# A change to a kernel

A Trainium2 kernel in raw Bass. Each change is traced through the code before it is run; then its result is given, and at the end why.

## The inputs

From the reference program:

~~~python
D_MODEL = 1024
BATCH = 1
SEQ = 512
DEPTH = 2
DEC_BATCH = 8
DEC_SEQ = 1
PAST_LEN = 512
PAGE_SIZE = 128
N_A_LAYERS = DEPTH // 2
N_B_LAYERS = DEPTH - N_A_LAYERS
SSM_EXPAND = 2
SSM_WIDTH = SSM_EXPAND * D_MODEL
SSM_GROUP = 16
SSM_GROUPS = SSM_WIDTH // SSM_GROUP
SSM_STATE = 64
SSM_CHUNK = 128
DT_MIN = 0.001
DT_MAX = 0.1
HEAD_DIM = 64
N_HEADS = D_MODEL // HEAD_DIM
ATTN_WIDTH = N_HEADS * HEAD_DIM
DILATION_GROUPS = ((128, 1), (512, 4), (2048, 16))
N_GROUPS = len(DILATION_GROUPS)
MAX_WINDOW = max(w for w, _ in DILATION_GROUPS)
ALIBI_MAX_EXP = 8.0
RMS_EPS = 1e-6
NEG_INF = -1e30
kernel_name = 'yoco_s5_dilated_alibi_step'
~~~

The reference program's inputs, by name, type and shape:

~~~text
x_prompt: float32 [1, 512, 1024]
x_sample: float32 [8, 1, 1024]
state_s5_re: float32 [1, 8, 128, 64]
state_s5_im: float32 [1, 8, 128, 64]
cache_kv: float32 [8, 512, 2, 16, 64]
a_norm_pre: float32 [1, 1024]
a_w_in: float32 [1, 1024, 4096]
a_lam_re: float32 [1, 128, 64]
a_lam_im: float32 [1, 128, 64]
a_log_dt: float32 [1, 128]
a_b_re: float32 [1, 128, 64, 16]
a_b_im: float32 [1, 128, 64, 16]
a_c_re: float32 [1, 128, 16, 64]
a_c_im: float32 [1, 128, 16, 64]
a_d: float32 [1, 2048]
a_w_glu: float32 [1, 2048, 4096]
a_b_glu: float32 [1, 4096]
a_w_out: float32 [1, 2048, 1024]
a_norm_post: float32 [1, 1024]
kv_norm: float32 [1024]
w_kv: float32 [1024, 2048]
b_norm_pre: float32 [1, 1024]
b_w_in: float32 [1, 1024, 4096]
b_w_out: float32 [1, 1024, 1024]
b_norm_post: float32 [1, 1024]
~~~

## The kernel

This version passes the check below. Parts that the changes do not touch are left out, as marked.

~~~python
import math
from contextlib import ExitStack
import concourse.bass as bass
from concourse import mybir
F32 = mybir.dt.float32
F32R = mybir.dt.float32r
ALU = mybir.AluOpType
ACT = mybir.ActivationFunctionType
AX_X = mybir.AxisListType.X
P = 128
D = 1024
DT = D // P
W2 = 2048
WT = W2 // P
SEQ = 512
NS = 8
TOK = SEQ + NS
CUTS = ((0, 256), (256, TOK))
G = 128
NP = G // 2
CH = 16
ST = 64
# ... lines 23 to 32 stand in the diff
HD = 64
SLOPE = [[2.0 ** (-8.0 * (g * N_HEADS + h + 1) / 48) for h in range(N_HEADS)] for g in range(3)]
class Memory:
# ... lines 36 to 39 left out
    def at(self, name, shape, offset, dtype=F32):
        size = 4
        for n in shape[1:]:
            size *= n
        size = (size + 31) // 32 * 32
        assert self.base + offset + size <= self.end, (name, offset, size, self.end - self.base)
        return self.nc.alloc_sbuf_tensor_at(name, shape, dtype, offset=self.base + offset), offset + size
class Dense:
    def __init__(self, nc, mem, name, units, first):
        def sem(x):
            return nc.alloc_semaphore(f"{name}_{x}")
        self.nc = nc
        self.mem = mem
        self.units = units
        self.first = first
# ... lines 55 to 74 left out
    def load_first(self, sp, before=None, total=0):
# ... lines 76 to 82 left out
    def split_hi_first(self, act, before=None, total=0):
# ... lines 84 to 97 left out
    def products(self, a, s, xh, xl, k0, first, last, wait_block=None):
        nc, mem = self.nc, self.mem
        for k in range(8):
            if wait_block:
                wait_block(k0 + k)
            terms = ((mem.wh, xh), (mem.wh, xl), (mem.wl, xh))
            for i, (w, x) in enumerate(terms):
                for lo, hi in CUTS:
                    ins = nc.tensor.matmul(
                        mem.acc[a][:, 256 + lo:256 + hi], w[s][:, k, :], x[:, k0 + k, lo:hi],
                        start=first and k == 0 and i == 0, stop=last and k == 7 and i == 2)
        ins.then_inc(self.unit_read, 1)
    def first_tiles(self, pe, xh, xl, wait_block):
        nc, mem = self.nc, self.mem
# ... lines 112 to 132 left out
def columns(acc):
    return acc[:, 256:256 + TOK]
def blocks(w):
    return w.rearrange("(k p) m -> p k m", p=P)
def cols(i, n=P):
    return bass.ds(i * n, n)
def paired(eng, start, end, body):
    if start % 2:
        body(start, 1, start // 2)
        start += 1
    if end - start >= 4:
        with eng.Fori(start // 2, end // 2) as h:
            body(2 * h, 0, h)
            body(2 * h + 1, 1, h)
    else:
        for i in range(start, end // 2 * 2):
            body(i, i % 2, i // 2)
    if end % 2:
        body(end - 1, 0, end // 2)
def plan(nc):
    mem = Memory(nc)
    o = 0
    mem.ident, o = mem.at("ident", [P, P], o)
    mem.ones, o = mem.at("ones", [P, P], o)
    mem.vec, o = mem.at("vec", [P, NVEC], o)
    mem.cst, o = mem.at("cst", [P, 8], o)
    o = 2048
    mem.xT, o = mem.at("xT", [P, DT, TOK], o)
    mem.acth_at = o
    mem.acth, o = mem.at("act_hi", [P, WT, TOK], o, F32R)
    mem.actl_at = o
    mem.actl, o = mem.at("act_lo", [P, WT, TOK], o, F32R)
    mem.ring_at = o
    mem.raw, mem.wh, mem.wl = [], [], []
# ... lines 167 to 169 left out
    for s in range(2):
        t, o = mem.at(f"w_hi{s}", [P, 8, P], o, F32R)
        mem.wh.append(t)
        t, o = mem.at(f"w_lo{s}", [P, 8, P], o, F32R)
        mem.wl.append(t)
    mem.rest = o
# ... lines 176 to 189 stand in the diff
    crow, a = mem.at("crow", [P, 2, 8, P], mem.acth_at + DT * TOK * 4)
    h0row, a = mem.at("h0row", [NP, 2, NS, P], a)
    assert a <= mem.actl_at
    mem.norm_a = nm = Norm(nc, mem, "norm_a", mem.actl_at + DT * TOK * 4)
# ... lines 194 to 202 left out
    acc, aux = mem.acc, mem.aux
    w_in = blocks(ten["a_w_in"][0, :, :])
    mem.u_proj = dn = Dense(nc, mem, "u_proj", 1, [w_in[:, :, cols(n)] for n in range(2)])
    with ExitStack() as ctx:
        def sem(x):
            return nc.alloc_semaphore(f"setup_{x}")
        x_in, v_in, c_in, h_in, l_in, b_in = (sem(x) for x in ("x_in", "vec_in", "c_in", "h0_in", "lam_in", "b_in"))
        masks = sem("masks")
        full, free = sem("transposed"), sem("moved")
        rows = sem("rows")
# ... lines 213 to 217 left out
        def _(sp):
# ... lines 219 to 232 left out
            for ri, name in enumerate(("a_c_re", "a_c_im")):
                c = ten[name][0, :, :, :].rearrange("(c e) o p -> e c o p", e=2)
                for t in range(8):
                    for e in range(2):
                        sp.dma_start(crow[:, ri, t, 64 * e:64 * e + 64], c[e, 8 * t:8 * t + 8, :, :]).then_inc(c_in, 16)
            for ri, name in enumerate(("state_s5_re", "state_s5_im")):
                sp.dma_start(h0row[:, ri, :, :], ten[name][0, :, :, :].rearrange("s (c e) p -> c s (e p)", e=2)).then_inc(h_in, 16)
            for ri, name in enumerate(("a_b_re", "a_b_im")):
                b = ten[name][0, :, :, :].rearrange("(c e) p i -> e p c i", e=2)
                for e in range(2):
                    sp.dma_start(mem.Bt[64 * e:64 * e + 64, ri, :, :], b[e]).then_inc(b_in, 16)
            sp.wait_ge(b_in, 64)
        @block.gpsimd
        def _(pool):
# ... lines 247 to 253 stand in the diff
            dn.split_lo_first(pool)
        @block.tensor
        def _(pe):
            dn.start(pe)
            nm.start(pe)
            pe.wait_ge(masks, 3)
            pe.wait_ge(rows, 1)
# ... lines 261 to 264 left out
            for f in range(DT):
# ... lines 266 to 269 left out
                nc.tensor.transpose(acc[f % 2][:, SEQ:SEQ + NS], xsam[:, P * f:P * f + P],
                                    mem.ident[0:NS, 0:NS]).then_inc(full, 1)
# ... lines 272 to 310 left out
        def _(v):
            count = [0]
            def link(ins):
                count[0] += 1
                ins.then_inc(dve, 1)
                v.wait_ge(dve, count[0])
# ... lines 317 to 376 left out
            v.sem_inc(free, 8)
            v.wait_ge(full, 9)
            v.tensor_copy(mem.vec[:, :], aux[3][:, 0:NVEC]).then_inc(free, 1)
# ... lines 380 to 383 left out
            for r in range(4):
                v.wait_ge(full, 10 + r)
                pairs = slice(NP // 2 * (r % 2), NP // 2 * (r % 2) + NP // 2)
# ... lines 387 to 393 stand in the diff
            return nc.alloc_semaphore(f"{name}_{x}")
        self.nc, self.mem, self.name = nc, mem, name
        self.sq = []
# ... lines 397 to 403 left out
        self.root, at = mem.at(f"{name}_root", [P, TOK], at)
        self.rstd, at = mem.at(f"{name}_rstd", [P, TOK], at)
# ... lines 406 to 409 left out
    def start(self, pe):
        pe.sem_inc(self.summed, 2)
# ... lines 412 to 414 left out
    def add(self, pe, f, q, first=False, last=False):
        pe.wait_ge(self.squared, f + 1)
        for h, (lo, hi) in enumerate(CUTS):
# ... lines 418 to 422 left out
        for h, (lo, hi) in enumerate(CUTS):
# ... lines 424 to 430 left out
    def apply(self, v, gains, first, n0=0):
        mem = self.mem
        def low(f):
            v.wait_ge(self.act_hi, n0 + f + 1)
            v.tensor_tensor(mem.actl[:, first + f, :], self.tmp[f % 2][:, :],
                            mem.acth[:, first + f, :].bitcast(F32), ALU.subtract).then_inc(self.act_lo, 1)
# ... lines 437 to 445 left out
    def apply_tile(self, v, gains, first, f, n0):
        mem = self.mem
# ... lines 448 to 450 left out
        v.tensor_tensor(mem.actl[:, first + f, :], self.tmp[f % 2][:, :],
                        mem.acth[:, first + f, :].bitcast(F32), ALU.subtract).then_inc(self.act_lo, 1)
        v.wait_ge(self.act_lo, n0 + f + 1)
    def apply_tile_hi(self, act, first, f, n0):
        act.wait_ge(self.scaled, n0 + f + 1)
        act.activation(self.mem.acth[:, first + f, :], self.tmp[f % 2][:, :], ACT.Copy).then_inc(self.act_hi, 1)
    def apply_hi(self, act, first, n0=0):
        for f in range(DT):
            act.wait_ge(self.scaled, n0 + f + 1)
            act.activation(self.mem.acth[:, first + f, :], self.tmp[f % 2][:, :], ACT.Copy).then_inc(self.act_hi, 1)
NB = 8
BG = G // NB
BP = BG // 2
def states(nc, mem, ten, dram):
    U = []
    o = mem.p1_at
# ... lines 467 to 486 stand in the diff
    su_s = su[:, SEQ:TOK].rearrange("(g i) s -> i g s", i=CH)
    with ExitStack() as ctx:
        def sem(x):
            return nc.alloc_semaphore(f"states_{x}")
        dn = mem.u_proj
        mem.z_proj = nxt = Dense(nc, mem, "z_proj", 1, [w[:, :, W2 + P * n:W2 + P * n + P] for n in range(2)])
        zeroed = sem("zeroed")
        u_copied, u_stored = sem("u_copied"), sem("u_stored")
        chunks_stored = [sem("chunks_stored0"), sem("chunks_stored1")]
# ... lines 496 to 502 stand in the diff
        @block.sync
        def _(sp):
            def load(b):
                for i in range(2):
                    dn.load(sp, 2 * b + i, i, w[:, :, cols(2 * b + i)])
            def store_chunks(b, s, turn):
                sp.wait_ge(U_in[s], 160 * turn + 160)
                at = dram["u_chunks"][bass.ds(b, 1), :, :, :].rearrange("b p g n -> (b p) g n")
                sp.dma_start(at, U[s][:, :, 0:YC]).then_inc(chunks_stored[s], 16)
            def store_and_gather(b, s, turn):
                for i in range(2):
                    sp.wait_ge(u_copied, 2 * b + i + 1)
                    sp.dma_start(su[cols(2 * b + i), :], ust[i][:, :]).then_inc(u_stored, 16)
# ... lines 516 to 518 left out
                for j in range(L):
                    sp.dma_start(U[s][CH * j:CH * j + CH, :, 0:NC], su_p[j, :, cols(b, BG), :]).then_inc(U_in[s], 16)
# ... lines 521 to 523 left out
            for s in range(2):
                sp.sem_inc(chunks_stored[s], 16)
            sp.wait_ge(zeroed, 2)
# ... lines 527 to 537 left out
            for s in range(2):
                sp.wait_ge(chunks_stored[s], 16 * (NB // 2) + 16)
        @block.gpsimd
        def _(pool):
# ... lines 542 to 547 stand in the diff
        def _(act):
            def copy_u(m, i, b):
                dn.wait_tile(act, m)
                act.wait_ge(u_stored, 32 * b + 32)
                act.activation(ust[i][:, :], columns(mem.acc[i]), ACT.Copy).then_inc(u_copied, 1)
                act.wait_ge(u_copied, m + 1)
                act.sem_inc(dn.acc_free[i], 1)
            def copy_tab(b):
                for r in range(4):
                    act.wait_ge(tr_full, 4 * b + r + 1)
# ... lines 558 to 574 stand in the diff
                    copy_u(2 * b - 2 + i, i, b - 1)
                    dn.split_hi(act, 2 * b + i, i, b)
# ... lines 577 to 583 stand in the diff
                copy_u(WT - 2 + i, i, NB - 1)
# ... lines 585 to 591 stand in the diff
            v.sem_inc(mul_done, 1)
            v.memset(skip[:, 0:P - CH], 0.0)
            v.tensor_reduce(skip[:, P - CH:P], mem.ident[:, :].rearrange("p (g i) -> p i g", i=CH), AX_X,
                            ALU.add).then_inc(masked, 1)
            v.wait_ge(masked, 1)
            v.wait_ge(zeroed, 3)
            def build(b, tab):
                def coef(z):
                    return mem.cb[:, :, z, cols(b, BP)].rearrange("p j c -> p c j").unsqueeze(3).broadcast_to([P, BP, L, CH])
                def inp(z):
                    return mem.Bt[:, z, cols(b, BP), :].unsqueeze(2).broadcast_to([P, BP, L, CH])
                for z in range(2):
                    v.wait_ge(mul_done, 6 * b + 3 * z + 1)
                    v.tensor_tensor(t1[:, :, :, :], coef(0), inp(z), ALU.mult).then_inc(mul_done, 1)
                    v.tensor_tensor(t2[:, :, :, :], coef(1), inp(1 - z), ALU.mult).then_inc(mul_done, 1)
                    v.wait_ge(mul_done, 6 * b + 3 * z + 3)
                    v.tensor_tensor(tab[:, :, z, :], t1[:, :, :, :].rearrange("p c j i -> p c (j i)"),
                                    t2[:, :, :, :].rearrange("p c j i -> p c (j i)"),
                                    ALU.subtract if z == 0 else ALU.add).then_inc(mul_done, 1)
                v.wait_ge(mul_done, 6 * b + 7)
                for e in range(2):
                    q = slice(64 * e, 64 * e + 64)
                    v.tensor_copy(cbd[q, :, 0, e, :], mem.Ct[q, 0, cols(b, BP), :])
# ... lines 615 to 623 stand in the diff
                if not first:
                    v.wait_ge(tr_full, 4 * b - 4)
                build(b, tab[q])
                copy_k(b)
# ... lines 628 to 631 left out
        def _(pe):
            pe.sem_inc(x_full, 8)
            pe.sem_inc(x_free, 2)
            pe.sem_inc(tr_free, 2)
            def tables(b, tab):
                pe.wait_ge(tab_ready, b + 1)
# ... lines 638 to 644 left out
                ins.then_inc(k_full, 1)
                for r in range(4):
                    pe.wait_ge(tr_free, 4 * b + r + 1)
                    for c in range(2):
                        for z in range(2):
# ... lines 650 to 663 stand in the diff
                        for z in range(2):
                            for e in range(2):
                                at = UC * (2 * (c % 2) + z)
                                ins = nc.tensor.matmul(aux[2 + r % 2][64 * e:64 * e + 64, at:at + UC],
# ... lines 668 to 673 left out
            def batch(b, q, h):
                u_tiles(b)
                inputs(b - 1, 1 - q, h if q == 1 else h - 1)
                tables(b, tab[q])
            u_tiles(1)
            tables(0, tab[0])
            inputs(0, 0, 0)
# ... lines 681 to 727 stand in the diff
            def tile(m, i, h):
# ... lines 729 to 734 stand in the diff
            for z, (pn, sn) in enumerate((("p_re", "s_re"), ("p_im", "s_im"))):
# ... lines 736 to 748 stand in the diff
            def silu(m, i, h):
                dn.wait_tile(act, m)
                act.wait_ge(z_stored[i], 16 * h + 16)
                act.activation(zst[i][:, :], columns(mem.acc[i]), ACT.Silu).then_inc(z_copied, 1)
                act.wait_ge(z_copied, m + 1)
                act.sem_inc(dn.acc_free[i], 1)
# ... lines 755 to 804 stand in the diff
                v.wait_ge(s_full, r + 1)
                v.tensor_copy(rows[:, 4 * r:4 * r + n, :],
                              aux[r % 4][0:NP, 0:P * n].rearrange("p (s m) -> p s m", m=P)).then_inc(s_free, 1)
        @block.tensor
        def _(pe):
            dn.start(pe)
            paired(pe, 0, WT, lambda m, a, h: dn.tile(pe, m, a, h, mem.acth, mem.actl))
            pe.wait_ge(ended, 1)
            flat = so[:, :, :, :].rearrange("p z s c -> p (z s) c")
            for r in range(5):
                if r == 4:
                    pe.wait_ge(s_free, 1)
                for q in range(4 * r, min(4 * r + 4, 18)):
                    ins = nc.tensor.transpose(aux[r % 4][0:NP, P * (q % 4):P * (q % 4) + P], flat[:, q, :], mem.ident[:, :])
# ... lines 819 to 1000 stand in the diff
    mem.yh, o = mem.at("y_hi", [P, WT, TOK], o, F32R)
    mem.yl, o = mem.at("y_lo", [P, WT, TOK], o, F32R)
    mem.glu_end = o
    sg, zt, yt = [], [], []
# ... lines 1005 to 1009 left out
    with ExitStack() as ctx:
        def sem(x):
            return nc.alloc_semaphore(f"gate_{x}")
        dn = mem.glu
        w_out = blocks(ten["a_w_out"][0, :, :])
        mem.a_out = nxt = Dense(nc, mem, "a_out", 2, [w_out[:, 8 * n:8 * n + 8, 0:P] for n in range(2)])
        z_in = [sem("z_in0"), sem("z_in1")]
        gated, prod = sem("gated"), sem("product")
        hi_r, lo_r = sem("hi_ready"), sem("lo_ready")
# ... lines 1019 to 1038 left out
        def _(pe):
            paired(pe, 1, 2 * WT, lambda m, a, h: dn.tile(pe, m, a, h, mem.acth, mem.actl))
# ... lines 1041 to 1082 left out
def residual(nc, mem, name, dn, ten_w, units, xh, xl, gains, o_at, norm_at, natural=False, next_norm=None,
             nxt=None):
# ... lines 1085 to 1087 left out
        def sem(x):
            return nc.alloc_semaphore(f"{name}_{x}")
# ... lines 1090 to 1174 left out
    mem.kv_norm = Norm(nc, mem, "norm_kv", mem.glu_end + 6 * TOK * 4)
    wk = blocks(ten["w_kv"])
    mem.proj = Dense(nc, mem, "proj", 1, [wk[:, :, cols(n)] for n in range(2)])
# ... lines 1178 to 1190 left out
def mixer(nc, mem, ten, dram):
# ... lines 1192 to 1224 left out
    rows, o = mem.at("sample_rows", [P, P], o)
# ... lines 1226 to 1242 left out
    half = 4096
    for n, at in enumerate([x + half * i for i in range(4) for x in (mem.rest, k_end, k_end + 4 * half)] +
                           [s_at, s_at + half, q_at, q_at + half]):
# ... lines 1246 to 1259 left out
    mem.ylo, _ = mem.at("o_lo", [P, DT, TOK], mem.acth_at, F32R)
    mem.yhi, _ = mem.at("o_hi", [P, DT, TOK], mem.actl_at, F32R)
    acc, aux = mem.acc, mem.aux
    bank = [acc[1][:, 0:512], acc[1][:, 512:1024]]
# ... lines 1264 to 1267 left out
    mem.b_out = nxt = Dense(nc, mem, "b_out", 1, [w_out[:, :, cols(n)] for n in range(2)])
# ... lines 1269 to 1292 left out
    with ExitStack() as ctx:
        def sem(x):
            return nc.alloc_semaphore(f"mix_{x}")
        dn, nm = mem.proj, mem.kv_norm
        kv_ready, t_full, t_moved = sem("kv_ready"), sem("rows_transposed"), sem("rows_moved")
# ... lines 1298 to 1306 left out
        sT_full, sT_moved, zeroed, qk = sem("d_scoresT"), sem("d_scoresT_moved"), sem("q_sample_zeroed"), sem("qk_new")
# ... lines 1308 to 1595 left out
        def _(v):
            count = [0]
            def link(ins):
                count[0] += 1
                ins.then_inc(dve, 1)
                v.wait_ge(dve, count[0])
# ... lines 1602 to 1618 left out
            def bias(n):
                f, h, r, half = unit(n)
# ... lines 1621 to 1649 left out
            def low(f):
                v.wait_ge(y_hi, f + 1)
                v.tensor_tensor(mem.ylo[:, f, 0:SEQ], ot[:, f, 0:SEQ], mem.yhi[:, f, 0:SEQ].bitcast(F32),
                                ALU.subtract).then_inc(y_lo, 1)
# ... lines 1654 to 1729 left out
            for e in range(2):
                half = slice(64 * e, 64 * e + 64)
# ... lines 1732 to 1742 left out
        def _(act):
# ... lines 1744 to 1770 left out
            def q_tile(t):
# ... lines 1772 to 1780 left out
                for e in range(2):
                    half = slice(HD * e, HD * e + HD)
# ... lines 1783 to 1802 left out
            def move_probs(n):
                f, h, r, half = unit(n)
# ... lines 1805 to 1866 left out
def write_y(nc, mem, ten, dram):
    yo, o = mem.at("y_rows", [P, 4, D], mem.acth_at)
    ys, o = mem.at("y_sample_rows", [NS, D], o)
    acc = mem.acc
    with ExitStack() as ctx:
        def sem(x):
            return nc.alloc_semaphore(f"write_{x}")
# ... lines 1874 to 1914 left out
OUTS = [("y_prompt", (1, SEQ, D)), ("y_sample", (NS, 1, D)), ("p_re", (1, 1, G, ST)), ("p_im", (1, 1, G, ST)),
        ("p_kv", (1, SEQ, 2, N_HEADS, HD)), ("s_re", (1, NS, G, ST)), ("s_im", (1, NS, G, ST)),
        ("s_kv", (NS, SEQ, 2, N_HEADS, HD))]
def trunk(nc, ten, phases=99):
# ... lines 1919 to 1928 stand in the diff
        mem.aux = [ctx.enter_context(nc.psum_tensor(f"aux{a}", [P, 512], F32)) for a in range(4)]
        mem.cache_moved = nc.alloc_semaphore("cache_moved")
# ... lines 1931 to 1940 left out
    at = 4 * (n % 32)[:, None, None] + np.arange(4)[None, :, None]
# ... lines 1942 to 1947 left out
    row = np.broadcast_to((n[None, :] - P), (P, P))
# ... lines 1949 to 1964 left out
    for name, shape in OUTS:
# ... lines 1966 to 1969 left out
~~~

## The check

Each version is built for the chip and then run in the instruction-level simulator with its race detector on. The run must end, and the outputs must be finite and agree with the reference within bounds. A version can fail by a data race, a semaphore race, a deadlock, NaN or inf, wrong values, a read of memory that it has not written, or a refusal by the build. The simulator fills memory that was never written with NaN and refuses most reads of bytes that still belong to an earlier tile.

## Change 1, to the kernel above

~~~diff
--- before.py
+++ after.py
@@ -23,10 +23,11 @@
 L = 8
 NC = SEQ // L
 EPS = 1e-6
-C_FIRST = NC + 1
+C_FIRST = NC
 C_LAST = C_FIRST + NS
 YC = C_FIRST + NS
 UC = C_LAST + NS
+XC = UC - NC + 1
 V_APRE, V_APOST, V_KV, V_BPRE, V_BPOST, V_D, V_BGLU = 0, 8, 16, 24, 32, 40, 56
 NVEC = 88
 N_HEADS = 16
@@ -176,14 +177,15 @@
     return mem
 def setup(nc, mem, ten, dram):
     R = mem.rest
-    mem.XH, o = mem.at("XH", [P, C_LAST, 2, NP], R)
+    mem.XH, o = mem.at("XH", [P, 2, NP, YC], R)
     mem.Ct, o = mem.at("Ct", [P, 2, NP, CH], o)
     mem.apow, o = mem.at("apow", [P, L + 1, 2, NP], o)
+    mem.kts, o = mem.at("kernel_rows", [P, WT, 2 * P - CH], o)
     mem.p3_at = o
+    mem.Xs, o = mem.at("Xs", [P, 2, NP, XC], o)
+    mem.scan_at = o
     mem.Bt, o = mem.at("Bt", [P, 2, NP, CH], o)
     mem.cb, o = mem.at("cb", [P, L, 2, NP], o)
-    mem.Xs, o = mem.at("Xs", [P, NS, 2, NP], o)
-    mem.Ksb, o = mem.at("Ksb", [P, G, CH], o)
     mem.p1_at = o
     a = mem.acth_at
     xtok, a = mem.at("xtok", [P, SEQ // P, D], a)
@@ -247,7 +249,7 @@
             pool.memset(mem.ident[:, :], 0.0).then_inc(masks, 1)
             pool.memset(mem.ones[:, :], 1.0)
             pool.memset(mem.cst[:, :], EPS)
-            pool.memset(mem.XH[:, 0, :, :], 0.0).then_inc(masks, 1)
+            pool.memset(mem.XH[:, :, :, 0], 0.0).then_inc(masks, 1)
             pool.wait_ge(masks, 2)
             pool.affine_select(out=mem.ident[:, :], in_=mem.ident[:, :], compare_op=ALU.not_equal, fill=1.0,
                                base=0, pattern=[[-1, P]], channel_multiplier=1).then_inc(masks, 1)
@@ -387,7 +389,7 @@
                 v.tensor_copy(mem.Ct[:, r // 2, pairs, :], aux[2 + r % 2][:, :].rearrange("p (c o) -> p c o", o=CH)).then_inc(free, 1)
             for ri in range(2):
                 v.wait_ge(full, 14 + ri)
-                v.tensor_copy(mem.XH[:, C_FIRST:C_LAST, ri, :], aux[2 + ri][:, :].rearrange("p (s c) -> p s c", s=NS))
+                v.tensor_copy(mem.XH[:, ri, :, C_FIRST:C_LAST], aux[2 + ri][:, :].rearrange("p (s c) -> p c s", s=NS))
 class Norm:
     def __init__(self, nc, mem, name, at):
         def sem(x):
@@ -467,20 +469,22 @@
     for s in range(2):
         t, o = mem.at(f"Ux{s}", [P, BG, UC], o)
         U.append(t)
-    tab = [mem.at("b_tab0", [P, BP, 2, P], o)[0], mem.at("b_tab1", [P, BP, 2, P], mem.actl_at + DT * TOK * 4)[0]]
-    o += BP * 2 * P * 4
-    tabT, o = mem.at("b_tabT", [P, BP, 2, P], o)
-    a = mem.acth_at + DT * TOK * 4
-    cbd, a = mem.at("c_blockdiag", [P, BP, 2, 2, CH], a)
-    kts, a = mem.at("kernel_rows", [P, 2, P], a)
-    skip, a = mem.at("skip_mask", [P, P], a)
     ust = []
     for s in range(2):
-        t, a = mem.at(f"u_out{s}", [P, TOK], a)
+        t, o = mem.at(f"u_out{s}", [P, TOK], o)
         ust.append(t)
+    cbd, o = mem.at("c_blockdiag", [P, BP, 2, 2, CH], o)
+    skip, o = mem.at("skip_mask", [P, P], o)
+    a = mem.acth_at + DT * TOK * 4
+    tabT, a = mem.at("b_tabT", [P, BP, 2, P], a)
     t1, a = mem.at("tab_t1", [P, BP, L, CH], a)
     t2, a = mem.at("tab_t2", [P, BP, L, CH], a)
     assert a <= mem.actl_at
+    tab, a = [], mem.actl_at + DT * TOK * 4
+    for s in range(2):
+        t, a = mem.at(f"b_tab{s}", [P, BP, 2, P], a)
+        tab.append(t)
+    assert a <= mem.ring_at
     aux = mem.aux
     su, w = dram["u"], blocks(ten["a_w_in"][0, :, :])
     su_p = su[:, 0:SEQ].rearrange("(g i) (j c) -> j i g c", i=CH, j=L)
@@ -496,7 +500,7 @@
         U_in = [sem("U_in0"), sem("U_in1")]
         tab_ready, mul_done = sem("tab_ready"), sem("mul_done")
         tr_full, tr_free = sem("tr_full"), sem("tr_free")
-        k_full, k_moved, k_free = sem("k_full"), sem("k_moved"), sem("k_free")
+        k_full, k_moved = sem("k_full"), sem("k_moved")
         masked = sem("skip_mask")
         x_full, x_free = sem("x_full"), sem("x_free")
         block = ctx.enter_context(nc.Block())
@@ -542,6 +546,7 @@
             for s in range(2):
                 pool.memset(U[s][:, :, :], 0.0).then_inc(zeroed, 1)
             pool.memset(cbd[:, :, :, :, :], 0.0).then_inc(zeroed, 1)
+            pool.memset(mem.kts[:, :, P:2 * P - CH], 0.0)
             paired(pool, 2, WT, lambda n, q, h: dn.split_lo(pool, n, q))
             nxt.split_lo_first(pool)
         @block.scalar
@@ -558,17 +563,13 @@
                     act.activation(tabT[:, 2 * r:2 * r + 2, :, :],
                                    aux[r % 2][:, :].rearrange("p (c z m) -> p c z m", c=2, z=2),
                                    ACT.Copy).then_inc(tr_free, 1)
-            def copy_k(b):
-                act.wait_ge(k_full, 2 * b + 2)
-                act.activation(mem.Ksb[:, cols(b, BG), :], aux[2][:, 256:512].rearrange("p (g o) -> p g o", o=CH),
-                               ACT.Copy).then_inc(k_free, 1)
             def copy_x(b):
                 for r in range(4):
                     act.wait_ge(x_full, 4 * (b + 2) + r + 1)
                     x = aux[2 + r % 2][:, 0:4 * UC].rearrange("p (c z n) -> p c z n", c=2, z=2)
                     pair = bass.ds(b * BP + 2 * r, 2)
-                    act.activation(mem.XH[:, 1:NC + 1, :, pair].rearrange("p n z c -> p c z n"), x[:, :, :, 0:NC], ACT.Copy)
-                    act.activation(mem.Xs[:, :, :, pair].rearrange("p n z c -> p c z n"), x[:, :, :, C_LAST:UC],
+                    act.activation(mem.XH[:, :, pair, 1:NC].rearrange("p z c n -> p c z n"), x[:, :, :, 0:NC - 1], ACT.Copy)
+                    act.activation(mem.Xs[:, :, pair, :].rearrange("p z c n -> p c z n"), x[:, :, :, NC - 1:UC],
                                    ACT.Copy).then_inc(x_free, 1)
             def batch(b, q, h, first=False):
                 for i in range(2):
@@ -577,7 +578,6 @@
                 if not first:
                     copy_x(b - 2)
                 copy_tab(b - 1)
-                copy_k(b - 1)
             batch(1, 1, 0, True)
             paired(act, 2, NB, batch)
             for i in range(2):
@@ -585,7 +585,6 @@
             nxt.split_hi_first(act, dn, WT)
             copy_x(NB - 2)
             copy_tab(NB - 1)
-            copy_k(NB - 1)
             copy_x(NB - 1)
         @block.vector
         def _(v):
@@ -615,9 +614,9 @@
                     ins = v.tensor_scalar(cbd[q, :, 1, e, :], mem.Ct[q, 1, cols(b, BP), :], -1.0, None, ALU.mult)
                 ins.then_inc(tab_ready, 1)
             def copy_k(b):
-                v.wait_ge(k_full, 2 * b + 1)
+                v.wait_ge(k_full, b + 1)
                 for t in range(2):
-                    ins = v.scalar_tensor_tensor(kts[:, t, :], skip[:, :], mem.vec[:, bass.ds(V_D + 2 * b + t, 1)],
+                    ins = v.scalar_tensor_tensor(mem.kts[:, bass.ds(2 * b + t, 1), 0:P].rearrange("p o k -> p (o k)"), skip[:, :], mem.vec[:, bass.ds(V_D + 2 * b + t, 1)],
                                                  aux[2][:, P * t:P * t + P], ALU.mult, ALU.add)
                 ins.then_inc(k_moved, 1)
             def batch(b, q, h, first=False):
@@ -650,14 +649,10 @@
                             ins = nc.tensor.transpose(aux[r % 2][:, 256 * c + P * z:256 * c + P * z + P],
                                                       tab[:, 2 * r + c, z, :], mem.ident[:, :])
                     ins.then_inc(tr_full, 1)
-                pe.wait_ge(k_moved, b + 1)
-                for t in range(2):
-                    ins = nc.tensor.transpose(aux[2][:, 256 + P * t:256 + P * t + P], kts[:, t, :], mem.ident[:, :])
-                ins.then_inc(k_full, 1)
             def inputs(b, s, turn):
                 pe.wait_ge(U_in[s], 160 * turn + 160)
                 pe.wait_ge(tr_free, 4 * b + 6)
-                pe.wait_ge(k_free, b + 1)
+                pe.wait_ge(k_moved, b + 1)
                 for r in range(4):
                     pe.wait_ge(x_free, 4 * b + r + 1)
                     for c in range(2 * r, 2 * r + 2):
@@ -681,47 +676,58 @@
             tables(1, tab[1])
             paired(pe, 2, NB, batch)
             inputs(NB - 1, 1, NB // 2 - 1)
+def c_table(mem, v, b, t1, t2, out, mul, n):
+    def power(z):
+        return mem.apow[:, 1:L + 1, z, cols(b, BP)].rearrange("p j c -> p c j").unsqueeze(3).broadcast_to([P, BP, L, CH])
+    def c(z):
+        return mem.Ct[:, z, cols(b, BP), :].unsqueeze(2).broadcast_to([P, BP, L, CH])
+    for z in range(2):
+        v.wait_ge(mul, 6 * n + 3 * z + 1)
+        v.tensor_tensor(t1[:, :, :, :], c(z), power(0), ALU.mult).then_inc(mul, 1)
+        v.tensor_tensor(t2[:, :, :, :], c(1 - z), power(1), ALU.mult).then_inc(mul, 1)
+        v.wait_ge(mul, 6 * n + 3 * z + 3)
+        a, d = (x[:, :, :, :].rearrange("p c j i -> p c (j i)") for x in (t1, t2))
+        if z == 0:
+            v.tensor_tensor(out[:, :, 0, :], a, d, ALU.subtract).then_inc(mul, 1)
+        else:
+            v.scalar_tensor_tensor(out[:, :, 1, :], a, -1.0, d, ALU.mult, ALU.subtract).then_inc(mul, 1)
+    v.wait_ge(mul, 6 * n + 7)
 def gate_and_scan(nc, mem, ten, dram):
-    o = mem.p1_at
+    o = mem.scan_at
     zst = []
     for s in range(2):
         t, o = mem.at(f"z_out{s}", [P, TOK], o)
         zst.append(t)
-    a8i, o = mem.at("a8_im_signed", [P, 2, NP], o)
-    m1, o = mem.at("scan_m1", [P, 2, NP], o)
-    m2, o = mem.at("scan_m2", [P, 2, NP], o)
+    a8, o = mem.at("a8_matrix", [P, 2, 2, NP], o)
+    m1, o = mem.at("scan_terms", [P, 2, 2, NP], o)
+    m2, o = mem.at("scan_sum", [P, 2, NP], o)
     so, o = mem.at("state_out", [P, 2, NS + 1, NP], o)
     s1, o = mem.at("state_t1", [P, NS, NP], o)
     s2, o = mem.at("state_t2", [P, NS, NP], o)
     srow, o = mem.at("state_rows", [NP, 2, NS + 1, P], o)
-    mem.T = []
-    for half in (mem.acth_at, mem.actl_at):
-        t = half + DT * TOK * 4
-        for n in range(2):
-            x, t = mem.at(f"toeplitz{len(mem.T)}", [P, BG, P], t)
-            mem.T.append(x)
-    zer = mem.Bt
+    a = mem.acth_at + DT * TOK * 4
+    mem.C_early, a = mem.at("c_tab_early", [P, BP, 2, P], a)
+    t1, a = mem.at("c_early_t1", [P, BP, L, CH], a)
+    t2, a = mem.at("c_early_t2", [P, BP, L, CH], a)
+    a, mem.U_early = mem.actl_at + DT * TOK * 4, []
+    for s in range(2):
+        t, a = mem.at(f"Uy_early{s}", [P, BG, YC], a)
+        mem.U_early.append(t)
     aux = mem.aux
     w = blocks(ten["a_w_in"][0, :, :])
-    kk = dram["k"].rearrange("i g (t o) -> i g t o", o=CH)
     with ExitStack() as ctx:
         def sem(x):
             return nc.alloc_semaphore(f"scan_{x}")
         dn = mem.z_proj
-        z_copied, k_stored, t_early = sem("z_copied"), sem("k_stored"), sem("toeplitz_early")
+        z_copied, u_early, mul = sem("z_copied"), sem("u_early"), sem("c_table")
         z_stored = [sem("z_stored0"), sem("z_stored1")]
-        zeroed, step, fin, ended = sem("zeroed"), sem("step"), sem("final"), sem("states_ready")
+        step, fin, ended = sem("step"), sem("final"), sem("states_ready")
         s_full, s_free, s_out = sem("rows_full"), sem("rows_moved"), sem("rows_stored")
         block = ctx.enter_context(nc.Block())
         @block.sync
         def _(sp):
             for s in range(2):
                 sp.sem_inc(z_stored[s], 16)
-            for j in range(L):
-                sp.dma_start(kk[:, :, 14 - j, :], mem.Ksb[CH * j:CH * j + CH, :, :]).then_inc(k_stored, 16)
-            sp.wait_ge(zeroed, 1)
-            for t in range(7):
-                sp.dma_start(kk[:, :, t, :], zer[0:CH, :, :, :].rearrange("p z c o -> p (z c) o")).then_inc(k_stored, 16)
             def store(m, i):
                 sp.wait_ge(z_copied, m + 1)
                 sp.dma_start(dram["z"][cols(m), :], zst[i][:, :]).then_inc(z_stored[i], 16)
@@ -729,6 +735,8 @@
                 dn.load(sp, m, i, w[:, :, bass.ds(W2 + m * P, P)])
                 store(m - 2, i)
             paired(sp, 2, WT, tile)
+            for s in range(2):
+                sp.dma_start(mem.U_early[s][:, :, :], dram["u_chunks"][s, :, :, :]).then_inc(u_early, 16)
             for i in range(2):
                 store(WT - 2 + i, i)
             sp.wait_ge(s_free, 5)
@@ -736,13 +744,11 @@
                 sp.dma_start(ten[pn][0, 0, :, :].rearrange("(c e) p -> c (e p)", e=2), srow[:, z, 0, :]).then_inc(s_out, 16)
                 sp.dma_start(ten[sn][0, :, :, :].rearrange("s (c e) p -> c s (e p)", e=2), srow[:, z, 1:NS + 1, :]).then_inc(s_out, 16)
             sp.wait_ge(s_out, 64)
-            sp.wait_ge(t_early, 16 * 4 * L)
-            sp.wait_ge(k_stored, 16 * 15)
+            sp.wait_ge(u_early, 32)
             for s in range(2):
                 sp.wait_ge(z_stored[s], 16 * (WT // 2) + 16)
         @block.gpsimd
         def _(pool):
-            pool.memset(zer[0:CH, :, :, :], 0.0).then_inc(zeroed, 1)
             paired(pool, 2, WT, lambda n, q, h: dn.split_lo(pool, n, q))
         @block.scalar
         def _(act):
@@ -755,50 +761,43 @@
             def tile(m, i, h):
                 silu(m - 2, i, h - 1)
                 dn.split_hi(act, m, i, h)
-            paired(act, 2, 6, tile)
-            act.wait_ge(k_stored, 16 * 15)
-            for b in range(4):
-                for j in range(L):
-                    act.dma_start(mem.T[b][CH * j:CH * j + CH, :, :],
-                                  dram["k"][:, cols(b, BG), CH * (7 - j):CH * (15 - j)]).then_inc(t_early, 16)
-            paired(act, 6, WT, tile)
+            paired(act, 2, WT, tile)
             for i in range(2):
                 silu(WT - 2 + i, i, WT // 2 - 1)
         @block.vector
         def _(v):
-            a8 = mem.apow[:, L, 0, :].unsqueeze(1).broadcast_to([P, 2, NP])
-            v.tensor_scalar(a8i[:, 0, :], mem.apow[:, L, 1, :], -1.0, None, ALU.mult)
-            v.tensor_copy(a8i[:, 1, :], mem.apow[:, L, 1, :]).then_inc(step, 1)
+            for z in range(2):
+                v.tensor_copy(a8[:, z, z, :], mem.apow[:, L, 0, :])
+                ins = v.tensor_scalar(a8[:, z, 1 - z, :], mem.apow[:, L, 1, :], 2.0 * z - 1.0, None, ALU.mult)
+            ins.then_inc(step, 1)
             v.wait_ge(step, 1)
-            with v.Fori(0, NC // 4) as h:
-                for q in range(4):
-                    c = 4 * h + q
-                    was = mem.XH[:, bass.ds(c, 1), :, :].rearrange("p n z c -> p (n z) c")
-                    now = mem.XH[:, bass.ds(c + 1, 1), :, :].rearrange("p n z c -> p (n z) c")
-                    v.tensor_tensor(m1[:, :, :], was, a8, ALU.mult)
-                    v.tensor_tensor(m2[:, 0, :], was[:, 1, :], a8i[:, 0, :], ALU.mult)
-                    v.tensor_tensor(m2[:, 1, :], was[:, 0, :], a8i[:, 1, :], ALU.mult).then_inc(step, 1)
-                    v.wait_ge(step, 3 * c + 2)
-                    v.tensor_tensor(m1[:, :, :], m1[:, :, :], m2[:, :, :], ALU.add).then_inc(step, 1)
-                    v.wait_ge(step, 3 * c + 3)
-                    v.tensor_tensor(now, now, m1[:, :, :], ALU.add).then_inc(step, 1)
-                    v.wait_ge(step, 3 * c + 4)
+            for c in range(NC):
+                was = mem.XH[:, :, :, c].unsqueeze(1).broadcast_to([P, 2, 2, NP])
+                now = mem.XH[:, :, :, c + 1] if c + 1 < NC else mem.Xs[:, :, :, 0]
+                v.tensor_tensor(m1[:, :, :, :], was, a8[:, :, :, :], ALU.mult).then_inc(step, 1)
+                v.wait_ge(step, 3 * c + 2)
+                v.tensor_tensor(m2[:, :, :], m1[:, :, 0, :], m1[:, :, 1, :], ALU.add).then_inc(step, 1)
+                v.wait_ge(step, 3 * c + 3)
+                v.tensor_tensor(now, now, m2[:, :, :], ALU.add).then_inc(step, 1)
+                v.wait_ge(step, 3 * c + 4)
             count = [0]
             def link(ins):
                 count[0] += 1
                 ins.then_inc(fin, 1)
                 v.wait_ge(fin, count[0])
-            hr = mem.XH[:, C_FIRST:C_LAST, 0, :]
-            hi = mem.XH[:, C_FIRST:C_LAST, 1, :]
+            hr, hi = (mem.XH[:, z, :, C_FIRST:C_LAST].rearrange("p c s -> p s c") for z in range(2))
             ar = mem.apow[:, 1, 0, :].unsqueeze(1).broadcast_to([P, NS, NP])
             ai = mem.apow[:, 1, 1, :].unsqueeze(1).broadcast_to([P, NS, NP])
             for z, (x, y, op) in enumerate(((hr, hi, ALU.subtract), (hi, hr, ALU.add))):
-                v.tensor_copy(so[:, z, 0, :], mem.XH[:, NC, z, :])
+                v.tensor_copy(so[:, z, 0, :], mem.Xs[:, z, :, 0])
                 v.tensor_tensor(s1[:, :, :], x, ar, ALU.mult)
                 link(v.tensor_tensor(s2[:, :, :], y, ai, ALU.mult))
                 link(v.tensor_tensor(s1[:, :, :], s1[:, :, :], s2[:, :, :], op))
-                link(v.tensor_tensor(so[:, z, 1:NS + 1, :], s1[:, :, :], mem.Xs[:, :, z, :], ALU.add))
+                link(v.tensor_tensor(so[:, z, 1:NS + 1, :], s1[:, :, :],
+                                     mem.Xs[:, z, :, NS + 1:XC].rearrange("p c s -> p s c"), ALU.add))
             v.sem_inc(ended, 1)
+            v.sem_inc(mul, 1)
+            c_table(mem, v, 0, t1, t2, mem.C_early, mul, 0)
             rows = srow[:, :, :, :].rearrange("p z s m -> p (z s) m")
             for r in range(5):
                 n = min(4, 18 - 4 * r)
@@ -819,182 +818,146 @@
                 ins.then_inc(s_full, 1)
 def outputs(nc, mem, ten, dram):
     o = mem.p3_at
-    T, U, C8, Y, hb, yt = mem.T[:], [], [], [], [], []
+    T, U, Yt, yt, C8 = [], [], [], [], []
     for s in range(2):
-        for name, shape, l in (("toeplitz_late", [P, BG, P], T), ("Uy", [P, BG, YC], U), ("Y", [P, BG, YC], Y),
-                               ("h_spread", [P, 2, BP // 2, 2, YC], hb), ("y_in", [P, TOK], yt)):
+        for name, shape, l in (("toeplitz", [P, L, BG * CH], T), ("Uy", [P, BG, YC], U),
+                               ("y_chunks", [YC, L, P], Yt), ("y_gelu", [P, TOK], yt)):
             t, o = mem.at(f"{name}{s}", shape, o)
             l.append(t)
-    T += T[4:]
     o = mem.ring_at
     t1, o = mem.at("c_t1", [P, BP, L, CH], o)
     t2, o = mem.at("c_t2", [P, BP, L, CH], o)
     for s in range(2):
         t, o = mem.at(f"c_tab{s}", [P, BP, 2, P], o)
         C8.append(t)
+    C8 = [mem.C_early] + [C8[b % 2] for b in range(1, NB)]
+    U = mem.U_early + [U[b % 2] for b in range(2, NB)]
     w_glu = blocks(ten["a_w_glu"][0, :, :])
     mem.glu = nxt = Dense(nc, mem, "glu", 2, [w_glu[:, 8 * n:8 * n + 8, W2:W2 + P] for n in range(2)])
     assert o <= mem.rest
-    aux = mem.aux
-    kk, sy = dram["k"], dram["y"]
-    sy_p = sy[:, 0:SEQ].rearrange("(g i) (j c) -> j i g c", i=CH, j=L)
-    sy_s = sy[:, SEQ:TOK].rearrange("(g i) s -> i g s", i=CH)
+    acc, aux = mem.acc, mem.aux
     with ExitStack() as ctx:
         def sem(x):
             return nc.alloc_semaphore(f"outputs_{x}")
-        zeroed = sem("zeroed")
-        T_in = [sem("T_in0"), sem("T_in1")]
+        t_full, t_moved = sem("toeplitz_full"), sem("toeplitz_moved")
         U_in = [sem("U_in0"), sem("U_in1")]
-        y_full, y_copied = sem("y_full"), sem("y_copied")
-        y_stored = [sem("y_stored0"), sem("y_stored1")]
-        y_in = [sem("y_in0"), sem("y_in1")]
-        mul, tab, dense = sem("mul_done"), sem("tab_ready"), sem("h_dense")
+        y_full, y_moved = sem("y_full"), sem("y_moved")
+        r_full = sem("rows_full")
+        mul, tab = sem("mul_done"), sem("tab_ready")
         gel, hi_r, lo_r = sem("gelu_done"), sem("hi_ready"), sem("lo_ready")
         block = ctx.enter_context(nc.Block())
         @block.sync
         def _(sp):
-            def load_t(b):
-                if b >= 6:
-                    sp.wait_ge(y_full, 2 * b - 2)
-                for j in range(L):
-                    sp.dma_start(T[b][CH * j:CH * j + CH, :, :],
-                                 kk[:, cols(b, BG), CH * (7 - j):CH * (15 - j)]).then_inc(T_in[b % 2], 16)
-            def load_u(b):
-                if b >= 2:
-                    sp.wait_ge(y_full, 2 * b - 2)
-                sp.dma_start(U[b % 2][:, :, :], dram["u_chunks"][b, :, :, :]).then_inc(U_in[b % 2], 16)
-            def store_y(b):
-                sp.wait_ge(y_copied, 4 * b + 4)
-                for j in range(L):
-                    sp.dma_start(sy_p[j, :, cols(b, BG), :], Y[b % 2][CH * j:CH * j + CH, :, 0:NC]).then_inc(y_stored[b % 2], 16)
-                sp.dma_start(sy_s[:, cols(b, BG), :], Y[b % 2][0:CH, :, C_FIRST:C_LAST]).then_inc(y_stored[b % 2], 16)
-            def fetch(b):
-                sp.wait_ge(y_stored[b % 2], 144 * (b // 2) + 144)
-                for i in range(2):
-                    m = 2 * b + i
-                    sp.wait_ge(lo_r, m + 1)
-                    sp.dma_start(yt[i][:, :], sy[cols(m), :]).then_inc(y_in[i], 16)
-            load_u(0)
-            load_u(1)
-            load_t(4)
-            load_t(5)
-            for b in range(NB):
-                store_y(b)
-                if b + 2 < NB:
-                    load_u(b + 2)
-                if b in (4, 5):
-                    load_t(b + 2)
-                if b >= 1:
-                    fetch(b - 1)
-            sp.wait_ge(mul, 6 * NB + 1)
+            for b in range(2, NB):
+                if b >= 4:
+                    sp.wait_ge(y_full, 4 * b - 4)
+                sp.dma_start(U[b][:, :, :], dram["u_chunks"][b, :, :, :]).then_inc(U_in[b % 2], 16)
+            sp.wait_ge(mul, 6 * (NB - 1) + 1)
             nxt.load_first(sp)
-            fetch(NB - 1)
             nxt.load_second(sp, [w_glu[:, 8 * n:8 * n + 8, 0:P] for n in range(2)])
         @block.gpsimd
         def _(pool):
-            for s in range(2):
-                pool.memset(hb[s][:, :, :, :, :], 0.0).then_inc(zeroed, 1)
             nxt.split_lo_first(pool)
         @block.tensor
         def _(pe):
-            for b in range(NB):
-                s = b % 2
-                if b >= 4:
-                    pe.wait_ge(T_in[s], 128 * ((b - 4) // 2) + 128)
-                pe.wait_ge(U_in[s], 16 * (b // 2) + 16)
-                pe.wait_ge(tab, b + 1)
-                for r in range(2):
-                    pe.wait_ge(dense, 2 * b + r + 1)
-                    if b:
-                        pe.wait_ge(y_copied, 4 * b + 2 * r - 2)
-                    for c in range(4 * r, 4 * r + 4):
-                        y = aux[2 * r + c % 4 // 2][:, 256 * (c % 2):256 * (c % 2) + 2 * YC]
+            def toeplitz(m):
+                if m:
+                    pe.wait_ge(t_moved, m)
+                for j in range(L):
+                    ins = nc.tensor.transpose(acc[0][:, P * j:P * j + P], mem.kts[:, m, CH * (7 - j):CH * (7 - j) + P],
+                                              mem.ident[:, :])
+                ins.then_inc(t_full, 1)
+            def products(m):
+                b, s = m // 2, m % 2
+                if b >= 2:
+                    pe.wait_ge(U_in[b % 2], 16 * (b // 2))
+                if b >= 1:
+                    pe.wait_ge(tab, b)
+                pe.wait_ge(t_moved, m + 1)
+                for c in range(4):
+                    if m >= 2:
+                        pe.wait_ge(y_moved, 2 * m - 3 + c // 2)
+                    y = aux[2 * s + c // 2][0:YC, 256 * (c % 2):256 * (c % 2) + 256]
+                    for e in range(2):
+                        g = 8 * s + 2 * c + e
+                        nc.tensor.matmul(y[:, P * e:P * e + P], U[b][:, g, :], T[b % 2][:, :, CH * g:CH * g + CH],
+                                         start=e == 0, stop=False, skip_group_check=True)
+                    for z in range(2):
                         for e in range(2):
-                            nc.tensor.matmul(y[:, YC * e:YC * e + YC], T[b][:, 2 * c + e, :], U[s][:, 2 * c + e, 0:YC],
-                                             start=e == 0, stop=False, skip_group_check=True)
-                        for z in range(2):
-                            ins = nc.tensor.matmul(y, C8[s][:, c, z, :], hb[r][:, z, c % 4, :, :].rearrange("p e n -> p (e n)"),
+                            q = slice(64 * e, 64 * e + 64)
+                            ins = nc.tensor.matmul(y[:, P * e:P * e + P], mem.XH[q, z, 4 * m + c, :], C8[b][q, 4 * s + c, z, :],
                                                    start=False, stop=z == 1, skip_group_check=True)
-                    ins.then_inc(y_full, 1)
+                    if c % 2:
+                        ins.then_inc(y_full, 1)
+            def rows(m):
+                pe.wait_ge(y_moved, 2 * m + 2)
+                if m:
+                    pe.wait_ge(gel, m)
+                for j in range(L):
+                    nc.tensor.transpose(acc[1][:, 256 + NC * j:256 + NC * j + NC], Yt[m % 2][0:NC, j, :], mem.ident[0:NC, 0:NC])
+                nc.tensor.transpose(acc[1][:, 256 + SEQ:256 + TOK], Yt[m % 2][C_FIRST:C_LAST, 0, :],
+                                    mem.ident[C_FIRST:C_LAST, C_FIRST:C_LAST]).then_inc(r_full, 1)
+            toeplitz(0)
+            for m in range(WT):
+                if m + 1 < WT:
+                    toeplitz(m + 1)
+                products(m)
+                if m:
+                    rows(m - 1)
+            rows(WT - 1)
             nxt.start(pe)
             nxt.early_tile(pe, mem.acth, mem.actl, lambda k: pe.wait_ge(lo_r, k + 3))
         @block.scalar
         def _(act):
-            def spread(b, r):
-                if b:
-                    act.wait_ge(y_full, 2 * b + r - 1)
-                else:
-                    act.wait_ge(zeroed, r + 1)
-                pairs = bass.ds(b * BP + BP // 2 * r, BP // 2)
-                for e in range(2):
-                    q = slice(64 * e, 64 * e + 64)
-                    ins = act.activation(hb[r][q, :, :, e, :], mem.XH[q, 0:YC, :, pairs].rearrange("p n z c -> p z c n"),
-                                         ACT.Copy)
-                ins.then_inc(dense, 1)
-            def copy_y(b, r):
-                if b >= 2:
-                    act.wait_ge(y_stored[b % 2], 144 * (b // 2))
-                act.wait_ge(y_full, 2 * b + r + 1)
-                for e in range(2):
-                    first = 8 * r + 4 * e
-                    act.activation(Y[b % 2][:, first:first + 4, :].rearrange("p (c g) n -> p c (g n)", g=2),
-                                   aux[2 * r + e][:, :].rearrange("p (c n) -> p c n", c=2)[:, :, 0:2 * YC],
-                                   ACT.Copy).then_inc(y_copied, 1)
+            def copy_t(m):
+                act.wait_ge(t_full, m + 1)
+                if m >= 4:
+                    act.wait_ge(y_full, 2 * m - 6)
+                act.activation(T[m // 2 % 2][:, :, P * (m % 2):P * (m % 2) + P],
+                               acc[0][:, :].rearrange("p (j k) -> p j k", j=L), ACT.Copy).then_inc(t_moved, 1)
+            def copy_y(m):
+                if m >= 2:
+                    act.wait_ge(r_full, m - 1)
+                for h in range(2):
+                    act.wait_ge(y_full, 2 * m + h + 1)
+                    act.activation(Yt[m % 2][:, :, 64 * h:64 * h + 64].rearrange("n j (g o) -> n j g o", o=CH),
+                                   aux[2 * (m % 2) + h][0:YC, :].rearrange("n (g j o) -> n j g o", g=4, j=L),
+                                   ACT.Copy).then_inc(y_moved, 1)
             def gelu(m):
-                i = m % 2
-                act.wait_ge(y_in[i], 16 * (m // 2) + 16)
-                act.activation(yt[i][:, :], yt[i][:, :], ACT.Gelu_apprx_tanh).then_inc(gel, 1)
+                act.wait_ge(r_full, m + 1)
+                act.wait_ge(lo_r, m + 1)
+                act.activation(yt[m % 2][:, :], columns(acc[1]), ACT.Gelu_apprx_tanh).then_inc(gel, 1)
                 act.wait_ge(gel, m + 1)
-                act.activation(mem.acth[:, m, :], yt[i][:, :], ACT.Copy).then_inc(hi_r, 1)
-            for r in range(2):
-                spread(0, r)
-            for b in range(NB):
-                for r in range(2):
-                    copy_y(b, r)
-                    if b + 1 < NB:
-                        spread(b + 1, r)
-                if b >= 2:
-                    gelu(2 * b - 4)
-                    gelu(2 * b - 3)
+                act.activation(mem.acth[:, m, :], yt[m % 2][:, :], ACT.Copy).then_inc(hi_r, 1)
+            copy_t(0)
+            for m in range(WT):
+                if m + 1 < WT:
+                    copy_t(m + 1)
+                copy_y(m)
+                if m:
+                    gelu(m - 1)
             nxt.split_hi_first(act)
-            for m in range(WT - 4, WT):
-                gelu(m)
+            gelu(WT - 1)
         @block.vector
         def _(v):
             v.sem_inc(lo_r, 2)
             v.sem_inc(mul, 1)
             def build(b):
-                s = b % 2
-                def power(z):
-                    return mem.apow[:, 1:L + 1, z, cols(b, BP)].rearrange("p j c -> p c j").unsqueeze(3).broadcast_to([P, BP, L, CH])
-                def c(z):
-                    return mem.Ct[:, z, cols(b, BP), :].unsqueeze(2).broadcast_to([P, BP, L, CH])
-                if b >= 2:
-                    v.wait_ge(y_full, 2 * b - 2)
-                for z in range(2):
-                    v.wait_ge(mul, 6 * b + 3 * z + 1)
-                    v.tensor_tensor(t1[:, :, :, :], c(z), power(0), ALU.mult).then_inc(mul, 1)
-                    v.tensor_tensor(t2[:, :, :, :], c(1 - z), power(1), ALU.mult).then_inc(mul, 1)
-                    v.wait_ge(mul, 6 * b + 3 * z + 3)
-                    a, d = (x[:, :, :, :].rearrange("p c j i -> p c (j i)") for x in (t1, t2))
-                    if z == 0:
-                        v.tensor_tensor(C8[s][:, :, 0, :], a, d, ALU.subtract).then_inc(mul, 1)
-                    else:
-                        v.scalar_tensor_tensor(C8[s][:, :, 1, :], a, -1.0, d, ALU.mult, ALU.subtract).then_inc(mul, 1)
-                v.wait_ge(mul, 6 * b + 7)
+                if b >= 3:
+                    v.wait_ge(y_full, 4 * b - 4)
+                c_table(mem, v, b, t1, t2, C8[b], mul, b - 1)
                 v.sem_inc(tab, 1)
             def low(m):
                 v.wait_ge(hi_r, m + 1)
                 v.tensor_tensor(mem.actl[:, m, :], yt[m % 2][:, :], mem.acth[:, m, :].bitcast(F32),
                                 ALU.subtract).then_inc(lo_r, 1)
-            build(0)
             build(1)
-            for b in range(2, NB):
-                build(b)
-                if b >= 3:
-                    low(2 * b - 6)
-                    low(2 * b - 5)
-            for m in range(WT - 6, WT):
+            for b in range(1, NB):
+                low(2 * b - 2)
+                if b + 1 < NB:
+                    build(b + 1)
+                low(2 * b - 1)
+            for m in range(WT - 2, WT):
                 low(m)
 def glu(nc, mem, ten, dram):
     o = mem.rest
@@ -1919,10 +1882,8 @@
     mem = plan(nc)
     dram = {
         "u": nc.dram_tensor("scratch_u", (W2, TOK), F32, kind="Internal").ap(),
-        "y": nc.dram_tensor("scratch_y", (W2, TOK), F32, kind="Internal").ap(),
         "z": nc.dram_tensor("scratch_z", (W2, TOK), F32, kind="Internal").ap(),
         "u_chunks": nc.dram_tensor("scratch_u_chunks", (NB, P, BG, YC), F32, kind="Internal").ap(),
-        "k": nc.dram_tensor("scratch_k", (CH, G, 15 * CH), F32, kind="Internal").ap(),
     }
     with ExitStack() as ctx:
         mem.acc = [ctx.enter_context(nc.psum_tensor(f"acc{a}", [P, 1024], F32)) for a in range(2)]
~~~

### Trace

1. Hunks in order.
- Constants: `C_FIRST` 65→64, so C_LAST=72, YC=72, UC=80, XC=17.
- setup layout: XH becomes [P,2,NP,72], `mem.kts` [P,16,240] becomes persistent, Xs becomes [P,2,NP,17], Ksb goes.
- Zero memset and h0 copy follow the new XH axes.
- states: ust, cbd and skip move to p1; tabT, t1 and t2 to the upper half of acth; both tabs to the upper half of actl. `k_free`, Act's `copy_k` and two PE transposes go; Pool zeroes the kts tail; copy_x is rewritten.
- gate_and_scan: the scan is unrolled over 64 chunks with a 2x2 matrix; C_early and U_early are prepared; `dram["k"]` traffic goes.
- outputs: Toeplitz tables from PE transposes in acc[0], y with chunks on partitions in aux, rows transposed back into acc[1].
- trunk: scratch y and k go.

2. Does everything fit? XH 36864, Ct 8192, apow 4608 and kts 15360 make 65024 to p3_at. Xs is 8704; Bt and cb are 12288. states then adds Ux 10240, ust 4160, cbd 2048, skip 512: 102976 above `mem.rest`. outputs adds 2·(8192+4608+4096+2080)=37952 to 65024, also 102976. If the unseen ring lines give two raw tiles of 4096, `rest` is 109824 and the top is 212800. Usable space is about 208 KiB, only slightly more. The base and `end` in `Memory` are left out, so this is thin but shows no overflow. The gate ends at 73728+24640=98368. Each upper half has 16640 bytes: tabT+t1+t2=16384, tabs 16384, C_early set 16384, U_early 9216. All fit.

3. Is copy_x complete? It writes XH slots 1..63 from x columns 0..62, and Xs slots 0..16 from columns 63..79. Slot 0 is zeroed in setup and 64..71 hold h0. Sample inputs at columns 72..79 land in Xs 9..16, which is `NS + 1:XC`. The sample gather into U is in unseen lines; its count, 8+2 DMAs, still matches 160. XH has no unwritten slot.

4. Removed waits in states. `k_full` now rises once per table; Vector waits b+1. PE `inputs` waits `k_moved` b+1 before aux[2] is overwritten, replacing k_free. No transpose now goes to aux[2] during Vector's read. Act reads aux[2] only after x_full, hence after k_moved. kts rows 2b+t are distinct, so no reuse guard is needed.

5. Is the kts write legal? `mem.kts[:, bass.ds(2 * b + t, 1), 0:P].rearrange("p o k -> p (o k)")` merges a size-1 axis of stride 240 with 128 elements. The addresses are 128 contiguous elements; whether the builder merges a unit axis is unknown, and nothing printed shows a refusal. Pool writes columns 128..239, Vector 0..127: disjoint bytes without a semaphore. PE reads both only in outputs, two blocks later.

6. Scan. a8[z,z]=re, a8[0,1]=-im, a8[1,0]=+im (`2.0 * z - 1.0`). m1[zo,zi]=h[zi]·a8[zo,zi]; m2 sums over zi. Right complex product. Semaphores: step=1 first; c=0 waits 2,3,4; c=31 waits 95,96,97; c=63 waits 191,192,193. Each follows its own increment. At c=63 `now` is Xs slot 0, read later as final state. All dependent Vector pairs carry a wait, as the Trainium skill's VectorE page requires. Operands have three free dims, like the earlier tables.

7. c_table early: mul=1, waits 1,3,4,6,7 with six increments. `s_free` is produced after it, so PE only waits longer. SP waits u_early 32, the full total of two DMAs.

8. Toeplitz meaning. The old table held kernel block 7-(k-j) for input time j, output time k, zeros if j>k. New output slice j transposes kts columns from 16(7-j): input block jj gets kernel block 7-j+jj, zeros beyond 7. Same table. Largest column 112+128=240, exact. `copy_t` lays out (j, group·o), and the matmul's rhs takes [P,8,16]=128 columns.

9. products: m=0 needs U_early and C_early. m=4 (b=2) waits U_in[0]≥16, tab≥2; m=15 waits U_in[1]≥48, tab≥7. Reuse: U for b=4 waits y_full 12, batches 0..2 done; C8 for b=3 waits 8, batch 1 done; T at m=4 waits y_full 2, m=0 done. aux at m=2 waits y_moved 1 then 2. Each guard reaches exactly the previous reader.

10. Accumulation bits. Each c starts with one start at e=0; e=1 finds cleared bits and overwrites. c=1 clears the bank again after c=0 is finished; data stays. Sums hold.

11. Row tiles. `mem.XH[q, z, 4 * m + c, :]` with q=0:64 then 64:128 writes disjoint columns of one bank from two row tiles. The PSUM page of the Trainium skill says different row tiles must not access one bank at once, and software must keep them apart; no wait stands between them. The sample transpose from partitions 64:72 similarly follows row-0 transposes. The skill reports a hardware error from such writes. Whether this check's detector flags two writes of the one TensorE queue is not stated. This remains the open risk, not a proven failure.

12. copy_y reads (g j o) with g=2(c%2)+e and writes groups 4h+g. rows: 64·j columns from 256, the fifth starting at 512, so no transpose straddles a bank; samples go to 768..775, inside `columns`. Yt's 72 rows start at partition 0. Identity slices are diagonal.

13. Circular waits? PE iteration m: toeplitz(m+1), products(m), rows(m-1); Act mirrors it. products(2b+2) needs build(b+1), behind low(2b-2), which needs gelu(2b-2), fed by rows(2b-2) in iteration 2b-1. No cycle. gelu(m) waits lo_r m+1, i.e. low(m-2). rows(m) waits gel m. gelu(15) follows the split, whose load waits mul 43=1+6·7; build(7) needs y_full 24 and stands behind low(10).

14. Overwrites: gelu(8) enters C_early and low(8) U_early, long after m=3's reads, chained through r_full. split_hi_first follows copy_y(15), y_full 32, so the C tables in the ring are finished. The unseen early tile, presumably on acc[0], comes after t_moved 16.

15. Weighing: values, counts and reuse guards close. Remaining doubts are same-bank row tiles (B), then the thin SBUF margin and the unit-axis merge (H). The riskiest new access that closes is PE's read of T against `copy_t`, held by `act.wait_ge(y_full, 2 * m - 6)`. The forecast is a pass, with the row-tile pair as main reservation.

Verdict before the run: it passes the check (chance of passing: 66 in 100).

### Result

The version failed with a data race.

~~~text
PsumBankConflict: PSUM bank conflict (core 0): PE WRITE(aux0) and the earlier PE WRITE(aux0) both use PSUM bank 4, partitions 0-31, and nothing orders them: the earlier instruction is PE instruction #2178 and engine PE is only synchronized with PE instructions through #2167. PSUM collision: two Tensor Engine matmuls from different row tiles (stationary operands at SBUF partitions 0 and 64, tiling mode 64x128) write the same PSUM bank quadrant (partitions 0-71 and 0-71) without ordering. The PE array runs different row tiles of one tiling mode concurrently; on trn2 this is NRT error 1004 (PSUM_COLLISION) at 4 or more fp32 columns per matmul and silently wrong sums at 1-2 columns.
Prior Instruction I-3126 :  PE Matmult out=[dt.float32@aux0_set:[[512, 72], [1, 128]]] in=[dt.float32@c_tab_early_2320_set:[[2048, 64], [1, 128]], dt.float32@XH_62_set:[[9216, 64], [1, 72]]] start_tensor_calc=False stop_tensor_calc=False tile_size=(64, 128) tile_position=(0, 0) 
Current Instruction I-3127 :  PE Matmult out=[dt.float32@aux0_set+128:[[512, 72], [1, 128]]] in=[dt.float32@c_tab_early_2320_set+131072:[[2048, 64], [1, 128]], dt.float32@XH_62_set+589824:[[9216, 64], [1, 72]]] start_tensor_calc=False stop_tensor_calc=False tile_size=(64, 128) tile_position=(64, 0) 
~~~

## Trying a fix

Step 11 found this fault. The message's I-3126 and I-3127 are the `XH`/`c_tab_early` matmuls for `e` 0 and 1: row tiles (0, 0) and (64, 0) of mode 64x128, writing aux0 columns 0 and 128 in bank 4. Its second suspect, the sample transpose from partitions 64 to 71, needs ordering too.

~~~diff
--- before.py
+++ after.py
@@ -843,5 +843,5 @@
         U_in = [sem("U_in0"), sem("U_in1")]
         y_full, y_moved = sem("y_full"), sem("y_moved")
-        r_full = sem("rows_full")
+        r_full, r_part = sem("rows_full"), sem("rows_part")
         mul, tab = sem("mul_done"), sem("tab_ready")
         gel, hi_r, lo_r = sem("gelu_done"), sem("hi_ready"), sem("lo_ready")
@@ -875,19 +875,19 @@
                     pe.wait_ge(tab, b)
                 pe.wait_ge(t_moved, m + 1)
+                if m >= 2:
+                    pe.wait_ge(y_moved, 2 * m - 2)
                 for c in range(4):
-                    if m >= 2:
-                        pe.wait_ge(y_moved, 2 * m - 3 + c // 2)
-                    y = aux[2 * s + c // 2][0:YC, 256 * (c % 2):256 * (c % 2) + 256]
+                    y = [aux[2 * s + e][0:YC, P * c:P * c + P] for e in range(2)]
                     for e in range(2):
                         g = 8 * s + 2 * c + e
-                        nc.tensor.matmul(y[:, P * e:P * e + P], U[b][:, g, :], T[b % 2][:, :, CH * g:CH * g + CH],
-                                         start=e == 0, stop=False, skip_group_check=True)
+                        nc.tensor.matmul(y[e], U[b][:, g, :], T[b % 2][:, :, CH * g:CH * g + CH],
+                                         start=True, stop=False, skip_group_check=True)
                     for z in range(2):
                         for e in range(2):
                             q = slice(64 * e, 64 * e + 64)
-                            ins = nc.tensor.matmul(y[:, P * e:P * e + P], mem.XH[q, z, 4 * m + c, :], C8[b][q, 4 * s + c, z, :],
+                            ins = nc.tensor.matmul(y[e], mem.XH[q, z, 4 * m + c, :], C8[b][q, 4 * s + c, z, :],
                                                    start=False, stop=z == 1, skip_group_check=True)
-                    if c % 2:
-                        ins.then_inc(y_full, 1)
+                            if c == 3 and z == 1:
+                                ins.then_inc(y_full, 1)
             def rows(m):
                 pe.wait_ge(y_moved, 2 * m + 2)
@@ -895,5 +895,7 @@
                     pe.wait_ge(gel, m)
                 for j in range(L):
-                    nc.tensor.transpose(acc[1][:, 256 + NC * j:256 + NC * j + NC], Yt[m % 2][0:NC, j, :], mem.ident[0:NC, 0:NC])
+                    ins = nc.tensor.transpose(acc[1][:, 256 + NC * j:256 + NC * j + NC], Yt[m % 2][0:NC, j, :], mem.ident[0:NC, 0:NC])
+                ins.then_inc(r_part, 1)
+                pe.wait_ge(r_part, m + 1)
                 nc.tensor.transpose(acc[1][:, 256 + SEQ:256 + TOK], Yt[m % 2][C_FIRST:C_LAST, 0, :],
                                     mem.ident[C_FIRST:C_LAST, C_FIRST:C_LAST]).then_inc(r_full, 1)
@@ -921,6 +923,6 @@
                 for h in range(2):
                     act.wait_ge(y_full, 2 * m + h + 1)
-                    act.activation(Yt[m % 2][:, :, 64 * h:64 * h + 64].rearrange("n j (g o) -> n j g o", o=CH),
-                                   aux[2 * (m % 2) + h][0:YC, :].rearrange("n (g j o) -> n j g o", g=4, j=L),
+                    act.activation(Yt[m % 2][:, :, :].rearrange("n j (c e o) -> n e j c o", e=2, o=CH)[:, h, :, :, :],
+                                   aux[2 * (m % 2) + h][0:YC, :].rearrange("n (c j o) -> n j c o", c=4, j=L),
                                    ACT.Copy).then_inc(y_moved, 1)
             def gelu(m):
~~~

Each aux bank now sees one 64-row tile only, besides the full-height Toeplitz products that the message did not flag. `y_full` still rises by two per tile, once per bank, and every reuse wait asks for an even total. Both banks are refilled only after `y_moved` reaches 2m-2. The sample transpose waits for the chunk transposes. Remaining risks are the strided `copy_y` view and a fault further on that the first message hid. Chance of passing: 77 in 100.

The patched version passed the check.

The run confirms that giving each row tile its own aux bank satisfies the check; the patched version was not run on a chip. The patch cures the fault. It gives up filling one aux bank while the other's `y_moved` is pending. "Its second suspect" is step 11's suspect: the message names aux0 only. That the sample transpose "needs ordering too" is unproven: the `r_part` wait may be more order than needed.

## Why change 1 failed

The rule is in the message and on the Trainium skill's PSUM page: different row tiles may not access one PSUM bank at once, and software must order them. Disjoint columns do not help. The message flags the pair for sharing a bank quadrant: both write partitions 0 to 71. The kernel before the change contracted over all 128 partitions, with `hb` holding each half spread against zeros, so these products had no 64-row tile.

A chip would be harmed: these matmuls write 128 columns each, and error 1004 is reported from 4 columns up.

The trace in hindsight. Step 11 found the right pair and rule, then set it aside: "Whether this check's detector flags two writes of the one TensorE queue is not stated." Step 15 turned that into a forecast of a pass. The PSUM page measures this case as a hardware error, so 128-column writes from partitions 0 and 64 with no wait already decided it. Matmuls completing in program order does not keep two row tiles from writing at the same time. Step 10 weighed the same writes for accumulation bits only, and its "Sums hold" is too strong while the tiles collide.

Step 11 also named the sample transpose in `rows`, from partitions 64:72 after transposes from 0:64, with columns 768 to 775 in the same bank as 512 to 767. The patched version puts a wait there, so its pass does not show whether the check would object without one. Likely the 8-row and 64-row operands fall in different tiling modes, while the message speaks of one mode. The byte sums and semaphore counts recount correctly.

To carry over. When a change splits a matmul's contraction over row tiles, check that matmuls from different row tiles of one tiling mode do not write the same 32-partition quadrant of one PSUM bank without a wait or an explicit drain between them. A separate bank for each row tile is the simple way; disjoint columns and one TensorE queue are not enough.
